# A change to a kernel

A Trainium2 kernel in raw Bass for eight cores. Each change is traced through the code before it is run; then its result is given, and at the end why.

## The inputs

From the reference program:

~~~python
D_MODEL = 1024
BATCH = 1
SEQ = 1024
DEPTH = 1
HEAD_DIM = 64
N_Q_HEADS = 8
N_KV_HEADS = 2
Q_PER_KV = N_Q_HEADS // N_KV_HEADS
ATTN_WIDTH = N_Q_HEADS * HEAD_DIM
KV_WIDTH = N_KV_HEADS * HEAD_DIM
WINDOW = 128
BLOCK = 128
ROPE_THETA = 500000.0
ROT_DIM = HEAD_DIM // 4
POOL_WINDOWS = (2, 4, 8, 16)
N_POOL_GROUPS = len(POOL_WINDOWS)
POOL_WIDTH = D_MODEL - ATTN_WIDTH
POOL_GROUP_WIDTH = POOL_WIDTH // N_POOL_GROUPS
MIX_WIDTH = ATTN_WIDTH + POOL_WIDTH
IN_PROJ_WIDTH = ATTN_WIDTH + 2 * KV_WIDTH + POOL_WIDTH
D_FF = 2816
FFN_RESIDUAL_WEIGHT = 0.5
LN_EPS = 1e-5
DEEPNORM_ALPHA = (2.0 * DEPTH) ** 0.25
DEEPNORM_BETA = (8.0 * DEPTH) ** -0.25
N_SUBLAYERS = 3
ADA_WIDTH = 3 * N_SUBLAYERS * D_MODEL
NEG_INF = -1e30
kernel_name = "hymba_swa_sink_multiscale_pool_macaron_deepnorm_adaln"
_drawn_inputs = setup_inputs
def setup_inputs(seed: int = 0) -> dict:
    key = jax.random.key(seed)
    ks = jax.random.split(key, 24)
    L, D = DEPTH, D_MODEL
    def nrm(k, shape, scale):
        return jax.random.normal(k, shape, jnp.float32) * scale
    v_cols = jnp.ones((IN_PROJ_WIDTH,), jnp.float32).at[
        ATTN_WIDTH + KV_WIDTH:ATTN_WIDTH + 2 * KV_WIDTH].set(DEEPNORM_BETA)
    return {
        "x": nrm(ks[0], (BATCH, SEQ, D), 1.0),
        "c": nrm(ks[1], (BATCH, D), 1.0),
        "w_ada": nrm(ks[2], (L, D, ADA_WIDTH), 0.1 * D ** -0.5),
        "b_ada": nrm(ks[3], (L, ADA_WIDTH), 0.01),
        "ffn1_w1": nrm(ks[4], (L, D, D_FF), D ** -0.5),
        "ffn1_w3": nrm(ks[5], (L, D, D_FF), D ** -0.5),
        "ffn1_w2": nrm(ks[6], (L, D_FF, D), DEEPNORM_BETA * D_FF ** -0.5),
        "ln1_g": 1.0 + nrm(ks[7], (L, D), 0.05),
        "ln1_b": nrm(ks[8], (L, D), 0.05),
        "w_in": nrm(ks[9], (L, D, IN_PROJ_WIDTH), D ** -0.5) * v_cols,
        "b_in": nrm(ks[10], (L, IN_PROJ_WIDTH), 0.01),
        "attn_sinks": nrm(ks[11], (L, N_Q_HEADS), 0.5),
        "w_pool": nrm(ks[12], (L, N_POOL_GROUPS, POOL_GROUP_WIDTH, POOL_GROUP_WIDTH), POOL_GROUP_WIDTH ** -0.5),
        "pool_scale": 1.0 + nrm(ks[13], (L, POOL_WIDTH), 0.1),
        "w_out": nrm(ks[14], (L, MIX_WIDTH, D), DEEPNORM_BETA * MIX_WIDTH ** -0.5),
        "b_out": nrm(ks[15], (L, D), 0.01),
        "ln2_g": 1.0 + nrm(ks[16], (L, D), 0.05),
        "ln2_b": nrm(ks[17], (L, D), 0.05),
        "ffn2_w1": nrm(ks[18], (L, D, D_FF), D ** -0.5),
        "ffn2_w3": nrm(ks[19], (L, D, D_FF), D ** -0.5),
        "ffn2_w2": nrm(ks[20], (L, D_FF, D), DEEPNORM_BETA * D_FF ** -0.5),
        "ln3_g": 1.0 + nrm(ks[21], (L, D), 0.05),
        "ln3_b": nrm(ks[22], (L, D), 0.05),
    }
def setup_inputs(seed=0):
    import zlib
    import numpy as np
    out = dict(_drawn_inputs(seed))
    spreads = {}
    factors = {'b_ada': 8.0, 'b_in': 21.408, 'attn_sinks': 30.059, 'b_out': 7.036}
    for name, (base, spread) in spreads.items():
        noise = np.random.default_rng([zlib.crc32(name.encode()), seed]).standard_normal(out[name].shape)
        drawn = base * np.exp(spread * noise) if base else spread * noise
        out[name] = __import__('jax').numpy.asarray(drawn.astype(out[name].dtype))
    for name, factor in factors.items():
        out[name] = (out[name] * factor).astype(out[name].dtype)
    return out
~~~

## The kernel

This version passes the check below. Parts that the changes do not touch are left out, as marked.

~~~python
import concourse.bass as bass
from concourse import mybir
from contextlib import ExitStack
NCORES = 8
P = 128
D = 1024
S = 1024
KC = D // P
H = 512
FF = 2816
BLOCKS = FF // (2 * P)
HEAD = 64
NH = 8
PER_KV = 4
IN_W = 1280
# ... lines 16 to 18 left out
PREV, OWN = 0, 1
ZA, ZB, ZC = BLOCKS, BLOCKS + 1, BLOCKS + 2
G0 = BLOCKS + 3
PANELS = G0 + BLOCKS
Z_COLS = {ZA: (0, 512), ZB: (512, 512), ZC: (1024, 256)}
Z_K, Z_V, Z_Q = 0, 128, 512
Z_POOL = (256, 384, 1024, 1152)
Z_PREV_W = 768
# ... lines 27 to 33 stand in the diff
LATE = (GT1, GT2, SH2, SC2, SH3, SC3, GT3)
GATES = (GT1, GT2, GT3)
PIECES = EARLY + 2 * len(LATE)
def unit_half(a):
# ... lines 38 to 57 stand in the diff
        order += [("w2", BLOCKS + b)] + ([("w", G0 + b + 5)] if b + 5 < BLOCKS else [])
        if b == BLOCKS - 4:
            order.append(("ada", ADA_END))
# ... lines 61 to 69 stand in the diff
NT = 578
U1, U2P, U2O, U3 = 0, 8, 12, 16
def above(eng, sem, n):
    if n > 0:
        eng.wait_ge(sem, n)
def layer(nc, t, o_out):
    f32, f32r, u32 = mybir.dt.float32, mybir.dt.float32r, mybir.dt.uint32
    ALU, ACT, AX = mybir.AluOpType, mybir.ActivationFunctionType, mybir.AxisListType
    cur = [(nc.sbuf_base + 31) // 32 * 32]
    def at(name, shape, dtype, offset=None):
        size = 4
        for x in shape[1:]:
            size *= x
        if offset is None:
            offset = cur[0]
            cur[0] += (size + 31) // 32 * 32
        return nc.alloc_sbuf_tensor_at(name, shape, dtype, offset=offset)
    raw_at = cur[0]
# ... lines 88 to 94 stand in the diff
    h = [at(f"h{i}", [P, D], f32) for i in range(2)]
    tmp = at("tmp", [P, D], f32)
    turned = tmp.rearrange("p (k n) -> p k n", n=P)
    gate = at("gate", [P, D], f32)
    c_row = at("c_row", [P, D], f32)
    c_one = tmp[0:1, :]
    g3_row, b3_row = (piece[(len(STREAM) - RAW) % RAW][:, i] for i in range(2))
    gated = at("gated", [P, 2, 2 * P], f32)
    halves_turned = (turned[:, 0:KC // 2], turned[:, KC // 2:KC])
    diagonal = (halves_turned, halves_turned, (gated.rearrange("p i (j n) -> p (i j) n", n=P), halves_turned[1]))
    gt_hi = [at(f"gt_hi{i}", [P, 2, P], f32r) for i in range(2)]
    gt_lo = [at(f"gt_lo{i}", [P, 2, P], f32r) for i in range(2)]
    tables = at("tables", [P, NT], f32)
    vec = at("vec", [P, NV], f32)
# ... lines 109 to 114 stand in the diff
    small = at("small", [P, 8 + 2 * 28 + KC], f32)
    warm = small[:, 5:6]
    mean_var, var_eps, half_pow, rstd = small[:, 0:2], small[:, 2:3], small[:, 3:4], small[:, 4:5]
    row_max, neg_max, sink_sh, sink_exp, row_sum, denom, recip = (
# ... lines 119 to 125 left out
    cur[0] = over
# ... lines 127 to 136 left out
    cur[0] = max(cur[0], end)
    assert cur[0] <= nc.sbuf_usable_end, (cur[0], nc.sbuf_usable_end)
    ident = tables[:, T_ID:T_ID + P]
    z = (z_prev, z_own)
    ctx = ExitStack()
    with ctx:
# ... lines 143 to 153 stand in the diff
        x_t, u32_ok, uh_ok, u_ready = sem("x_t"), sem("u32_ok"), sem("uh_ok"), sem("u_ready")
        up_done, silu_ok, g_ok, t_done, gh_ok, gl_ok, down_done = (sem(n) for n in (
            "up_done", "silu_ok", "g_ok", "t_done", "gh_ok", "gl_ok", "down_done"))
        part_done, gated_sum, ln_in, ln_stat, ln_mv, ln_var, ln_rstd, n_ok, nt_done = (sem(n) for n in (
            "part_done", "gated_sum", "ln_in", "ln_stat", "ln_mv", "ln_var", "ln_rstd", "n_ok", "nt_done"))
        z_done, z_ok, rope_part, rope_ok, kt_done, kt_ok, qt_done, qt_ok = (sem(n) for n in (
            "z_done", "z_ok", "rope_part", "rope_ok", "kt_done", "kt_ok", "qt_done", "qt_ok"))
        diff_done, diff_ok, pool_done, pooled_ok = (sem(n) for n in ("diff_done", "diff_ok", "pool_done", "pooled_ok"))
        sink_ok, sc_done, prev_ok, sel_ok, max_ok, neg_ok, sd_ok, exp_ok, den_ok, rec_ok, prob_ok = (sem(n) for n in (
            "sink_ok", "sc_done", "prev_ok", "sel_ok", "max_ok", "neg_ok", "sd_ok", "exp_ok", "den_ok", "rec_ok", "prob_ok"))
        pt_done, pt_ok, pv_done, attn_ok, turned_ok = (sem(n) for n in ("pt_done", "pt_ok", "pv_done", "attn_ok", "turned_ok"))
        res_t, res_ok, keep_ok = sem("res_t"), sem("res_ok"), sem("keep_ok")
        last_in, centred, out_ok, stored = sem("last_in"), sem("centred"), sem("out_ok"), sem("stored")
        UP, TR = 4, 6
# ... lines 168 to 170 left out
        def part_of(cols, bank):
            return ps[:, bank, 0:cols.stop - cols.start]
        NORM_BANKS = ((0, 1), (6, 7), (6, 7), (6, 7))
        RES_BANKS = {1: (6, 7), 2: (0, 1)}
        def step(e):
            if e < E2:
# ... lines 177 to 182 stand in the diff
                return z_done, {ZA: 2, ZB: 3, ZC: 5}[w]
            return up_done, E2 + w - G0 + 1
        def down_through(e):
            if e < E2 and GATINGS[e][0] == BLOCKS - 1:
                return part_done, PARTS_BEFORE[GATINGS[e][1] + 1]
            return down_done, e + 1 - sum(b == BLOCKS - 1 for b, _ in GATINGS[:e])
        def w2_used(v):
# ... lines 190 to 209 stand in the diff
        def _(sp):
            def load(n):
                kind, x = STREAM[n]
                if n >= RAW:
                    sp.wait_ge(*used(n - RAW))
                dst = raw[n % RAW]
                if kind == "ada":
                    dst, src = piece[n % RAW], t["ada"][x]
                elif kind == "wo":
                    src = t["w_out"][x]
                elif x < BLOCKS:
                    src = t["up"][0, x]
                elif x < G0:
                    src = t["w_in"][:, :, Z_COLS[x][0]:Z_COLS[x][0] + Z_COLS[x][1]]
# ... lines 224 to 253 stand in the diff
            sp.wait_ge(stored, 32)
        @block.gpsimd
        def _(pool):
            pool.memset(ones[:, :], 1.0).then_inc(ones_ok, 1)
            pool.memset(half_pow, -0.5).then_inc(ones_ok, 1)
            def rows(dst, name, landed):
                pool.dma_start(dst, t[name].broadcast_to([P, t[name].shape[1]])).then_inc(landed, 16)
            pool.wait_ge(ada_sum, EARLY * GROUPS)
# ... lines 262 to 272 left out
            pool.wait_ge(*used(len(STREAM) - RAW))
            rows(g3_row, "ln3_g", last_in)
            rows(b3_row, "ln3_b", last_in)
            power(3)
# ... lines 277 to 292 stand in the diff
            def up(e, k0=0, k1=KC, base=None):
                f, i, tile, w = step(e)
                if k0 == 0 and e >= 2:
                    pe.wait_ge(g_ok, e - 1)
                mm = panel_product(bank(e), w, tile, k0, k1, base, first=tile == PREV or f == 1)
                if k1 == KC:
                    mm.then_inc(up_done, 1)
                    return mm
            def gated_transposes(e):
                pe.wait_ge(g_ok, e + 1)
                if e >= 2:
                    pe.wait_ge(gl_ok, e - 1)
                if e in SPREAD_AT:
                    pe.wait_ge(gate_ok, 2 * SPREAD_AT[e][0] + SPREAD_AT[e][1] + 1)
                for j in range(2):
                    mm = pe.transpose(ps[:, TR + e % 2, j * P:(j + 1) * P], gated[:, e % 2, j * P:(j + 1) * P], ident)
                mm.then_inc(t_done, 1)
            def down(e):
# ... lines 311 to 316 stand in the diff
                    out = part_of(cols, at_bank)
                    for j in range(2):
                        pe.matmul(out, gt_hi[e % 2][:, j], w2_hi[s][:, j, cols], start=(i == 0 and j == 0), stop=False)
                        pe.matmul(out, gt_hi[e % 2][:, j], w2_lo[s][:, j, cols], start=False, stop=False)
                        mm = pe.matmul(out, gt_lo[e % 2][:, j], w2_hi[s][:, j, cols], start=False, stop=(last and j == 1))
                    if last:
                        mm.then_inc(part_done, 1)
                if not last:
                    mm.then_inc(down_done, 1)
# ... lines 326 to 329 left out
            def norm_transposes(l, tile):
                for k in range(KC):
                    if k % 4 == 0:
                        pe.wait_ge(n_ok, 2 * l + k // 4 + 1)
                    mm = pe.transpose(ps[:, NORM_BANKS[l][k // 4], k % 4 * P:(k % 4 + 1) * P], h[tile][:, k * P:(k + 1) * P], ident)
                    if k % 4 == 3:
                        mm.then_inc(nt_done, 1)
            def residual_transposes(l):
                for half in range(2):
                    pe.wait_ge(turned_ok, 8 * (l - 1) + 4 * half + 4)
                    for c in range(4):
                        mm = pe.transpose(ps[:, RES_BANKS[l][half], c * P:(c + 1) * P], turned[:, 4 * half + c], ident)
                    mm.then_inc(res_t, 1)
            pe.wait_ge(ones_ok, 2)
            pe.wait_ge(c_in, 16)
            for half in range(2):
                mm = pe.matmul(ps[:, TR + half], ones[0:1, :], c_one[:, half * H:(half + 1) * H], start=True, stop=True)
# ... lines 347 to 373 stand in the diff
            down(E2 - 1)
            pe.wait_ge(g_ok, E2)
            def project(w, tile, out, k0=0, k1=KC, base=None):
                mm = panel_product(ps[:, out, 0:width(w)], w, tile, k0, k1, base, first=tile == PREV or w == ZB)
                if k1 == KC:
                    mm.then_inc(z_done, 1)
            project(ZA, PREV, 4, 0, 6, U2P)
            pe.wait_ge(gl_ok, E2)
# ... lines 382 to 386 left out
            for tile in range(2):
                mm = pe.transpose(ps[:, 2, tile * P:(tile + 1) * P], z[tile][:, Z_K:Z_K + P], ident)
            mm.then_inc(kt_done, 1)
# ... lines 390 to 393 left out
            for c in range(PER_KV):
                mm = pe.transpose(ps[:, 3, c * P:(c + 1) * P], z_own[:, Z_Q + c * P:Z_Q + (c + 1) * P], ident)
            mm.then_inc(qt_done, 1)
            pe.wait_ge(z_ok, 1)
            project(ZC, OWN, 4)
            def out_product(part, ks, first, last):
# ... lines 400 to 406 stand in the diff
                return mm
            def scores(kv):
                rows = slice(kv * HEAD, (kv + 1) * HEAD)
                above(pe, sel_ok, kv)
                for c in range(PER_KV):
                    mm = pe.matmul(ps[:, c // 2, c % 2 * 2 * P:(c % 2 + 1) * 2 * P], q_t[rows, c],
                                   k_t[rows].rearrange("p t n -> p (t n)"), start=True, stop=True)
                mm.then_inc(sc_done, 1)
            def prob_transposes(kv):
                pe.wait_ge(prob_ok, kv + 1)
                for c in range(PER_KV):
                    mm = pe.transpose(ps[:, TR + kv, c * P:(c + 1) * P], probs[:, kv, c], ident)
                mm.then_inc(pt_done, 1)
            def values(kv):
                rows = slice(kv * HEAD, (kv + 1) * HEAD)
                pe.wait_ge(pt_ok, 2 * kv + 2)
                for tile in (OWN, PREV):
                    v = z[tile][:, Z_V + kv * HEAD:Z_V + (kv + 1) * HEAD]
                    mm = pe.matmul(ps[rows, 2], v, pt[:, tile].rearrange("p c n -> p (c n)"), start=(tile == OWN), stop=(tile == PREV))
# ... lines 426 to 472 left out
            gated_transposes(E2 + BLOCKS - 1)
            pe.wait_ge(res_ok, 4)
            spread(2, 1, 1)
            down(E2 + BLOCKS - 1)
        @block.scalar
# ... lines 478 to 489 stand in the diff
                    if v >= 2:
                        act.wait_ge(*w2_used(v - 2))
                act.activation(w2_hi[v % 2][:, j], w2_raw[v % 2][:, j], ACT.Copy).then_inc(w2h_ok, 1)
            def silu(e):
                act.wait_ge(up_done, e + 1)
                if e >= 2:
                    act.wait_ge(t_done, e - 1)
                act.activation(gated[:, e % 2], ps[:, UP + e % 2, 0:2 * P], ACT.Silu).then_inc(silu_ok, 1)
            def gated_high(e):
                act.wait_ge(t_done, e + 1)
                if e >= 2:
                    act.wait_ge(*down_through(e - 2))
                src = ps[:, TR + e % 2, 0:2 * P].rearrange("p (j n) -> p j n", j=2)
                act.activation(gt_hi[e % 2][:, :, :], src, ACT.Copy).then_inc(gh_ok, 1)
            def modulate(l):
                sub = 1 + l // 2
                act.wait_ge(coef_ok, 3 * sub)
                for k in range(KC):
                    if k % 4 == 0:
                        act.wait_ge(nt_done, 2 * l + k // 4 + 1)
                    act.activation(tmp[:, k * P:(k + 1) * P], ps[:, NORM_BANKS[l][k // 4], k % 4 * P:(k % 4 + 1) * P], ACT.Identity,
                                   bias=coef[:, sub, 1, k:k + 1], scale=coef[:, sub, 0, k:k + 1]).then_inc(u32_ok, 1)
            def residual(l):
                act.wait_ge(keep_ok, 5)
                act.wait_ge(u_ready, (U2O, U3)[l - 1] + KC // 2)
                for k in range(KC):
                    act.activation(turned[:, k], ps[:, NORM_BANKS[l][k // 4], k % 4 * P:(k % 4 + 1) * P], ACT.Identity,
                                   bias=keep[:, l - 1, 1, k:k + 1], scale=keep[:, l - 1, 0, k:k + 1]).then_inc(turned_ok, 1)
# ... lines 518 to 521 left out
            def diagonals(g, half):
# ... lines 523 to 528 left out
                for c in range(KC // 2):
                    k = unit * KC + KC // 2 * half + c
                    act.activation(diagonal[g][half][:, c], ident, ACT.Copy, scale=mods[:, k:k + 1]).then_inc(diag_ok, 1)
            def gate_store(g, half, bank):
# ... lines 533 to 535 left out
                act.activation(gate[:, half * H:(half + 1) * H], ps[:, bank], ACT.Copy,
                               scale=1.0 if GATES[g] == GT2 else 0.5).then_inc(gate_ok, 1)
            def spread_gate(e):
                if e in SPREAD_AT:
                    gate_store(*SPREAD_AT[e], TR + e % 2)
            def load_table(func):
                act.wait_ge(ones_ok, 2)
                act.activation(warm, ones[:, 0:1], func).then_inc(warm_ok, 1)
# ... lines 544 to 569 stand in the diff
                spread_gate(2 * i + 1)
                silu(2 * i + 1)
                for j in range(2):
                    w2_high(i + 1, j)
                if i == DIAGONALS_IN:
# ... lines 575 to 660 left out
        def _(dve):
            def w2_low(v, j0, j1):
                for j in range(j0, j1):
                    dve.wait_ge(w2h_ok, 2 * v + j + 1)
                    dve.tensor_tensor(w2_lo[v % 2][:, j], w2_raw[v % 2][:, j], w2_hi[v % 2][:, j].bitcast(f32), ALU.subtract).then_inc(w2l_ok, 1)
            def gate_product(e):
                dve.wait_ge(silu_ok, e + 1)
                dve.tensor_tensor(gated[:, e % 2], gated[:, e % 2], ps[:, UP + e % 2, 2 * P:4 * P], ALU.mult).then_inc(g_ok, 1)
            def gated_low(e):
                dve.wait_ge(gh_ok, e + 1)
                src = ps[:, TR + e % 2, 0:2 * P].rearrange("p (j n) -> p j n", j=2)
                dve.tensor_tensor(gt_lo[e % 2][:, :, :], src, gt_hi[e % 2][:, :, :].bitcast(f32), ALU.subtract).then_inc(gl_ok, 1)
# ... lines 673 to 694 stand in the diff
                dve.scalar_tensor_tensor(y, y, 1.0 if unit in GATES else 0.0, vec[:, V_BADA + b:V_BADA + b + GROUPS],
                                         ALU.add, ALU.add).then_inc(mod_ok, 2)
            def coefs(s):
                a, b = coef[:, s, 0], coef[:, s, 1]
                sh, sc = (mods[:, u * KC:(u + 1) * KC] for u in ((SH2, SC2), (SH3, SC3))[s - 1])
                g, beta = (vec[:, v:v + KC] for v in ((V_G1, V_B1), (V_G2, V_B2))[s - 1])
                dve.wait_ge(mod_ok, 2 * pieces_of((SC2, SC3)[s - 1]))
                dve.scalar_tensor_tensor(a, sc, 1.0, g, ALU.add, ALU.mult).then_inc(coef_ok, 1)
                dve.scalar_tensor_tensor(b, sc, 1.0, beta, ALU.add, ALU.mult).then_inc(coef_ok, 1)
                dve.wait_ge(coef_ok, 3 * s - 1)
                dve.tensor_tensor(b, b, sh, ALU.add).then_inc(coef_ok, 1)
            def keep_coefs(l):
                g, beta = (vec[:, v:v + KC] for v in ((V_G1, V_B1), (V_G2, V_B2))[l - 1])
                dve.tensor_scalar(keep[:, l - 1, 0], g, ALPHA, None, ALU.mult).then_inc(keep_ok, 1)
                if l == 2:
                    dve.tensor_scalar(keep[:, 1, 1], beta, ALPHA, None, ALU.mult).then_inc(keep_ok, 1)
                    return
                bias = small[:, 64:64 + KC]
                dve.wait_ge(mod_ok, 2 * pieces_of(GT2))
# ... lines 714 to 725 stand in the diff
                    x_h, x_l = u_hi[:, tile, 2 * pair:2 * pair + 2], u_lo[:, tile, 2 * pair:2 * pair + 2]
                    dve.wait_ge(u32_ok, KC * (l + 1) + 2 * pair + 2)
                    dve.tensor_copy(x_h, u).then_inc(uh_ok, 1)
                    dve.wait_ge(uh_ok, KC + KC // 2 * l + pair + 1)
                    dve.tensor_tensor(x_l, u, x_h.bitcast(f32), ALU.subtract).then_inc(u_ready, 1)
            def norm_stats(l):
                x = h[0] if l == 0 else h[1]
                dve.wait_ge(gate_ok, (2, 2, 4, 6)[l])
                dve.wait_ge(u_ready, (U2P, U2O, U3, U3 + KC // 2)[l])
                before = PARTS_BEFORE[l]
                for i, (cols, bank) in enumerate(PARTS[l]):
                    dve.wait_ge(part_done, before + i + 1)
                    dve.tensor_tensor(tmp[:, cols], part_of(cols, bank), gate[:, cols], ALU.mult).then_inc(gated_sum, 1)
                    dve.wait_ge(gated_sum, before + i + 1)
                    if l >= 2:
                        dve.wait_ge(res_ok, 2 * (l - 2) + cols.start // H + 1)
                        dve.tensor_tensor(x[:, cols], tmp[:, cols], h[0][:, cols], ALU.add).then_inc(ln_in, 1)
                    else:
                        dve.scalar_tensor_tensor(x[:, cols], x[:, cols], ALPHA, tmp[:, cols], ALU.mult, ALU.add).then_inc(ln_in, 1)
# ... lines 745 to 749 left out
                dve.tensor_scalar(var_eps, mean_var[:, 1:2], EPS, None, ALU.add).then_inc(ln_var, 1)
            def normalise(l):
                x = h[0] if l == 0 else h[1]
                dve.wait_ge(ln_rstd, l + 1)
# ... lines 754 to 787 stand in the diff
                gated_low(2 * i)
                for a in sums_in(i - 1)[1]:
                    ada_store(a)
                for a, g in sums[n // 4:n - n // 3]:
# ... lines 792 to 797 left out
                w2_low(i + 1, 0, 2)
            e = E2 - 4
            gate_product(e)
            low_part(dve, BLOCKS - 1, 0, 4)
# ... lines 802 to 808 stand in the diff
            dve.wait_ge(sinks_in, 16)
            dve.tensor_scalar(neg_sinks, sinks[:, 0:NH], -1.0, None, ALU.mult).then_inc(sink_ok, 1)
# ... lines 811 to 817 stand in the diff
            low_part(dve, ZA, 0, 2)
            gate_product(e + 3)
            normalise(0)
            low_part(dve, ZA, 2, 3)
            gated_low(e + 3)
# ... lines 823 to 829 stand in the diff
            def z_store(n):
                w, tile = ((ZA, PREV), (ZA, OWN), (ZB, OWN), (ZC, PREV), (ZC, OWN))[n]
                c0, cn = Z_COLS[w]
                dve.wait_ge(z_done, n + 1)
# ... lines 834 to 836 left out
                dve.tensor_tensor(z[tile][:, to:to + cn], ps[:, z_bank[n], 0:cn], b_in[:, c0:c0 + cn], ALU.add).then_inc(z_ok, 1)
# ... lines 838 to 934 left out
    tables = np.zeros((P, NT), np.float32)
# ... lines 936 to 947 left out
        c0 = T_ROPE + 2 * rot * tile
# ... lines 949 to 968 left out
    ada = v["w_ada"].T.reshape(9, KC, P, D)
    early = [np.concatenate([ada[u, 2 * q:2 * q + 2] for u in (SC1, SH1)]) for q in range(EARLY)]
    late = [ada[unit, GROUPS * half:GROUPS * (half + 1)] for unit, half in map(unit_half, range(EARLY, PIECES))]
    up, down = [], []
    for f in ("ffn1", "ffn2"):
        w1, w3 = (v[f + n].reshape(D, BLOCKS, 2 * P) for n in ("_w1", "_w3"))
        up.append(np.concatenate([w1, w3], axis=2).reshape(KC, P, BLOCKS, H).transpose(2, 1, 0, 3))
# ... lines 976 to 990 left out
    for core in range(NCORES):
        rows = np.stack([x[core - 1] if core else np.zeros_like(x[0]), x[core]])
        tables, window = _tables(core)
# ... lines 994 to 1000 left out
~~~

## The check

Each version is built for the chip and then run in the instruction-level simulator with its race detector on. The run must end, and the outputs must be finite and agree with the reference within bounds. A version can fail by a data race, a semaphore race, a deadlock, NaN or inf, wrong values, a read of memory that it has not written, or a refusal by the build. The simulator fills memory that was never written with NaN and refuses most reads of bytes that still belong to an earlier tile.

## Change 1, to the kernel above

~~~diff
--- before.py
+++ after.py
@@ -27,7 +27,9 @@
 GATINGS = [(b, tile) for b in range(BLOCKS - 2) for tile in (PREV, OWN)]
 GATINGS += [(b, tile) for tile in (PREV, OWN) for b in (BLOCKS - 2, BLOCKS - 1)]
 E2 = len(GATINGS)
-BUSY = range(1, BLOCKS - 2)
+FIRST = 3
+STAGES = KC
+BUSY = range(FIRST, BLOCKS - 2)
 GROUPS = H // P
 EARLY = 4
 SH1, SC1, GT1, SH2, SC2, GT2, SH3, SC3, GT3 = range(9)
@@ -38,20 +40,21 @@
     return LATE[(a - EARLY) // 2], (a - EARLY) % 2
 def pieces_of(unit):
     return EARLY + 2 * (LATE.index(unit) + 1)
-ADA_AHEAD = {2: (4,), 3: (5,), 4: (6, 7), 5: (8,), 6: (9, 10), 7: (11,), 8: (12, 13)}
-SUMS_IN = {2: 4, 3: 6, 4: 6, 5: 6, 6: 6, 7: 6, 8: 6}
-ADA_LAST, ADA_MIX, ADA_END = 14, (15, 16), 17
+ADA_AHEAD = {3: (4,), 4: (5, 6), 5: (7,), 6: (8, 9), 7: (10,), 8: (11, 12)}
+SUMS_IN = {3: 6, 4: 6, 5: 6, 6: 6, 7: 6, 8: 6}
+ADA_LAST, ADA_MIX, ADA_END = (13, 14), (15, 16), 17
 def sums_in(b):
     before, through = (sum(n for x, n in SUMS_IN.items() if x < b + y) for y in (0, 1))
     return [(EARLY + n // GROUPS, n % GROUPS) for n in range(before, through)], range(EARLY + before // GROUPS, EARLY + through // GROUPS)
-DIAGONALS_IN = 4
-SPREAD_AT = {11: (0, 0), 12: (0, 1)}
+DIAGONALS_IN = 6
+SPREAD_AT = {15: (0, 0), 16: (0, 1)}
 def stream():
-    order = [("ada", 0), ("ada", 1), ("ada", 2), ("w", 0), ("ada", 3), ("w", 1), ("w2", 0), ("w", 2), ("w2", 1)]
-    for b in BUSY:
+    order = [("w2", 1), ("w", FIRST), ("w2", 2)]
+    for b in range(FIRST - 1, BLOCKS - 2):
         ahead = [("ada", a) for a in ADA_AHEAD.get(b + 1, ())]
         order += ahead[:1] + [("w2", b + 1), ("w", b + 2)] + ahead[1:]
-    order += [("ada", ADA_LAST), ("w", ZA), ("w2", BLOCKS - 1), ("w", ZB), ("w", ZC)] + [("ada", a) for a in ADA_MIX]
+    order += [("ada", a) for a in ADA_LAST]
+    order += [("w", ZA), ("w2", BLOCKS - 1), ("w", ZB), ("w", ZC)] + [("ada", a) for a in ADA_MIX]
     order += [("wo", 0), ("wo", 1)] + [("w", w) for w in range(G0, G0 + 3)] + [("w2", BLOCKS), ("w2", BLOCKS + 1)]
     order += [("w", G0 + b) for b in range(3, 7)]
     for b in range(2, BLOCKS):
@@ -61,9 +64,8 @@
     return order
 RAW, HIGH = 6, 2
 ORDER = stream()
-STREAM = [what for what in ORDER if what[0] != "w2"]
+STREAM = [("stage", k) for k in range(STAGES)] + [what for what in ORDER if what[0] != "w2"]
 PLACE = {what: n for n, what in enumerate(STREAM)}
-QUARTERED = 6
 V_BADA, V_G1, V_B1, V_G2, V_B2, V_BOUT, V_PS = 0, 72, 80, 88, 96, 104, 112
 NV = 116
 T_ID, T_OWN, T_OWN_T, T_PREV_T, T_ROPE, T_FLAG, T_NEG = 0, 128, 256, 384, 512, 576, 577
@@ -88,7 +90,12 @@
     raw = [at(f"raw{s}", [P, KC, H], f32) for s in range(RAW)]
     piece = [at(f"piece{s}", [P, GROUPS, D], f32, raw_at + s * KC * H * 4) for s in range(RAW)]
     low = [at(f"low{s}", [P, KC, H], f32r, raw_at + s * KC * H * 4) for s in range(RAW)]
+    high_at = cur[0]
     high = [at(f"high{s}", [P, KC, H], f32r) for s in range(HIGH)]
+    s_ada = [at(f"s_ada{s}", [P, 2, D], f32, raw_at + s * KC * H * 4) for s in range(RAW)]
+    s_raw = [at(f"s_raw{s}", [P, FIRST, H], f32, raw_at + s * KC * H * 4 + 2 * D * 4) for s in range(RAW)]
+    s_low = [at(f"s_low{s}", [P, FIRST, H], f32r, raw_at + s * KC * H * 4 + 2 * D * 4) for s in range(RAW)]
+    s_high = [at(f"s_high{j}", [P, FIRST, H], f32r, high_at + j * 4 * H * 4) for j in range(2 * HIGH)]
     mixed = at("mixed", [P, KC, P], f32, cur[0])
     u_hi = at("u_hi", [P, 2, KC, P], f32r)
     u_lo = at("u_lo", [P, 2, KC, P], f32r)
@@ -109,6 +116,7 @@
     ones = at("ones", [P, P], f32)
     mods = at("mods", [P, 9 * KC], f32)
     coef = at("coef", [P, 3, 2, KC], f32)
+    base1 = at("base1", [P, 2, KC], f32)
     keep = at("keep", [P, 2, 2, KC], f32)
     sinks = at("sinks", [P, 2 * NH], f32)
     stats = at("stats", [P, 18], f32)
@@ -143,11 +151,13 @@
         ps = ctx.enter_context(nc.psum_tensor("ps", [P, 8, H], f32))
         def sem(name):
             return ctx.enter_context(nc.semaphore(name))
-        raw_in = [[sem(f"raw_in{s}_{q}") for q in range(GROUPS)] for s in range(RAW)]
+        raw_in = [sem(f"raw_in{s}") for s in range(RAW)]
+        s_w_in = [sem(f"s_w_in{s}") for s in range(RAW)]
         w2_in = [sem(f"w2_in{s}") for s in range(2)]
         vec_in, c_in, tables_in, x_in, sinks_in, mix_in = (sem(n) for n in ("vec_in", "c_in", "tables_in", "x_in", "sinks_in", "mix_in"))
         ones_ok, c_ok, warm_ok, c_spread = sem("ones_ok"), sem("c_ok"), sem("warm_ok"), sem("c_spread")
         high_ok, low_ok = sem("high_ok"), sem("low_ok")
+        base_ok, s_high_ok, s_low_ok, stage_done = sem("base_ok"), sem("s_high_ok"), sem("s_low_ok"), sem("stage_done")
         w2h_ok, w2l_ok = sem("w2h_ok"), sem("w2l_ok")
         ada_sum, mod_ok, coef_ok = sem("ada_sum"), sem("mod_ok"), sem("coef_ok")
         diag_ok, spread_done, gate_ok = sem("diag_ok"), sem("spread_done"), sem("gate_ok")
@@ -177,6 +187,8 @@
                 return 0, GATINGS[e][0], GATINGS[e][1], GATINGS[e][0]
             return 1, e - E2, OWN, G0 + e - E2
         def panel_used(w):
+            if w == FIRST - HIGH:
+                return stage_done, 2 * HIGH + 2
             if w < BLOCKS:
                 return up_done, GATINGS.index((w, OWN)) + 1
             if w < G0:
@@ -190,20 +202,23 @@
             return down_through(GATINGS.index((v, OWN)) if v < BLOCKS else E2 + v - BLOCKS)
         def used(n):
             kind, x = STREAM[n]
+            if kind == "stage":
+                return (stage_done, x + 1) if x < STAGES - 1 else (up_done, 2 * FIRST)
             return {"w": panel_used(x), "wo": (part_done, PARTS_BEFORE[2] + 1 + 2 * x), "ada": (ada_sum, GROUPS * (x + 1))}[kind]
-        def landed(eng, n, q):
-            if n < QUARTERED:
-                eng.wait_ge(raw_in[n % RAW][q], 16 * (n // RAW + 1))
-            else:
-                eng.wait_ge(raw_in[n % RAW][0], 16 * (n // RAW + 1))
+        def landed(eng, n):
+            eng.wait_ge(raw_in[n % RAW], 16 * (n // RAW + 1))
+        def high_of(w):
+            return high[(w + 1) % HIGH]
+        def parts_ready(w, q):
+            return 4 * (w - FIRST) + q + 1
         def width(w):
             return Z_COLS[w][1] if w in Z_COLS else H
         def low_part(eng, w, q0, q1):
             s = PLACE["w", w] % RAW
             for q in range(q0, q1):
-                eng.wait_ge(high_ok, 4 * w + q + 1)
+                eng.wait_ge(high_ok, parts_ready(w, q))
                 k, n = slice(2 * q, 2 * q + 2), width(w)
-                eng.tensor_tensor(low[s][:, k, 0:n], raw[s][:, k, 0:n], high[w % HIGH][:, k, 0:n].bitcast(f32),
+                eng.tensor_tensor(low[s][:, k, 0:n], raw[s][:, k, 0:n], high_of(w)[:, k, 0:n].bitcast(f32),
                                   ALU.subtract).then_inc(low_ok, 1)
         block = ctx.enter_context(nc.Block())
         @block.sync
@@ -224,30 +239,39 @@
                     dst = dst[:, :, 0:width(x)]
                 else:
                     src = t["up"][1, x - G0]
-                if n < QUARTERED:
-                    rows = src.shape[1] // GROUPS
-                    for q in range(GROUPS):
-                        part = slice(q * rows, (q + 1) * rows)
-                        sp.dma_start(dst[:, part], src[:, part]).then_inc(raw_in[n % RAW][q], 16)
-                else:
-                    sp.dma_start(dst[:, :, :], src).then_inc(raw_in[n % RAW][0], 16)
+                sp.dma_start(dst[:, :, :], src).then_inc(raw_in[n % RAW], 16)
             def load_w2(v):
                 if v == BLOCKS:
                     sp.wait_ge(pv_done, 2)
                 elif v >= 2 and v != BLOCKS + 1:
                     sp.wait_ge(*w2_used(v - 2))
                 sp.dma_start(w2_raw[v % 2][:, :, :], t["down"][v // BLOCKS, v % BLOCKS]).then_inc(w2_in[v % 2], 16)
+            def stage_ada(k):
+                if k >= RAW:
+                    sp.wait_ge(ada_sum, 2 * (k - RAW) + 2)
+                groups = slice(k % 2, GROUPS, 2)
+                sp.dma_start(s_ada[k % RAW][:, :, :], t["ada"][k // 2][:, groups]).then_inc(raw_in[k % RAW], 16)
+            def stage_panels(k):
+                if k >= RAW:
+                    sp.wait_ge(stage_done, k - RAW + 1)
+                sp.dma_start(s_raw[k % RAW][:, :, :], t["up"][0, 0:FIRST, :, k].rearrange("b p n -> p b n")).then_inc(s_w_in[k % RAW], 16)
             sp.dma_start(c_one, t["c"]).then_inc(c_in, 16)
+            stage_ada(0)
+            sp.dma_start(vec[:, :], t["vec"]).then_inc(vec_in, 16)
+            sp.dma_start(tables[:, :], t["tables"]).then_inc(tables_in, 16)
+            for tile in range(2):
+                sp.dma_start(h[tile][:, :], t["x_rows"][tile]).then_inc(x_in, 16)
+            for k in range(STAGES):
+                if k + 1 < STAGES:
+                    stage_ada(k + 1)
+                else:
+                    load_w2(0)
+                stage_panels(k)
             for kind, x in ORDER:
                 if kind == "w2":
                     load_w2(x)
-                    continue
-                load(PLACE[kind, x])
-                if (kind, x) == ("ada", 0):
-                    sp.dma_start(vec[:, :], t["vec"]).then_inc(vec_in, 16)
-                    sp.dma_start(tables[:, :], t["tables"]).then_inc(tables_in, 16)
-                    for tile in range(2):
-                        sp.dma_start(h[tile][:, :], t["x_rows"][tile]).then_inc(x_in, 16)
+                else:
+                    load(PLACE[kind, x])
             for half, cols in enumerate(halves):
                 sp.wait_ge(out_ok, half + 1)
                 sp.dma_start(o_out[:, cols], h[1][:, cols]).then_inc(stored, 16)
@@ -277,16 +301,16 @@
         @block.tensor
         def _(pe):
             def panel_product(out, w, tile, k0, k1, base=None, per=2, first=False, last=KC - 1):
-                hs, ls, n = w % HIGH, PLACE["w", w] % RAW, width(w)
+                w_h, w_l, n = high_of(w), low[PLACE["w", w] % RAW], width(w)
                 for k in range(k0, k1):
                     if k % 2 == 0 and first:
-                        pe.wait_ge(low_ok, 4 * w + k // 2 + 1)
+                        pe.wait_ge(low_ok, parts_ready(w, k // 2))
                     if base is not None and k % per == 0:
                         pe.wait_ge(u_ready, base + k // per + 1)
                     x_h, x_l = u_hi[:, tile, k], u_lo[:, tile, k]
-                    pe.matmul(out, x_h, high[hs][:, k, 0:n], start=(k == 0), stop=False)
-                    pe.matmul(out, x_h, low[ls][:, k, 0:n], start=False, stop=False)
-                    mm = pe.matmul(out, x_l, high[hs][:, k, 0:n], start=False, stop=(k == last))
+                    pe.matmul(out, x_h, w_h[:, k, 0:n], start=(k == 0), stop=False)
+                    pe.matmul(out, x_h, w_l[:, k, 0:n], start=False, stop=False)
+                    mm = pe.matmul(out, x_l, w_h[:, k, 0:n], start=False, stop=(k == last))
                 return mm
             def bank(e):
                 return ps[:, UP + e % 2]
@@ -311,6 +335,8 @@
                 f, i, tile, w = step(e)
                 v = BLOCKS * f + i
                 s, last = v % 2, i == BLOCKS - 1
+                if e < 2:
+                    pe.wait_ge(g_ok, 2 * e + 2)
                 pe.wait_ge(gl_ok, e + 1)
                 pe.wait_ge(w2l_ok, 2 * v + 2)
                 for cols, at_bank in PARTS[tile if f == 0 else 3]:
@@ -347,27 +373,50 @@
             mm.then_inc(c_spread, 1)
             pe.wait_ge(tables_in, 16)
             pe.wait_ge(x_in, 32)
-            for k in range(KC):
+            def x_transposes(k):
+                if k >= 4:
+                    pe.wait_ge(uh_ok, k - 3)
                 for tile in range(2):
-                    n = k % 2 * 2 + tile
-                    mm = pe.transpose(ps[:, k // 2, n * P:(n + 1) * P], h[tile][:, k * P:(k + 1) * P], ident)
-                if k % 2 == 1:
-                    mm.then_inc(x_t, 1)
-            for q in range(EARLY):
-                for tile in range(2):
-                    mm = panel_product(bank(tile), 0, tile, 2 * q, 2 * q + 2, U1, per=1, first=tile == PREV)
-                    if q == EARLY - 1:
-                        mm.then_inc(up_done, 1)
-            gated_transposes(0)
-            for e in range(2, E2):
+                    c0 = k % 2 * 2 * P + tile * P
+                    mm = pe.transpose(ps[:, TR + k % 4 // 2, c0:c0 + P], h[tile][:, k * P:(k + 1) * P], ident)
+                mm.then_inc(x_t, 1)
+            def stage(k, e):
+                s, j, p, tile = k % RAW, k % (2 * HIGH), e // 2, e % 2
+                x_h, x_l = u_hi[:, tile, k], u_lo[:, tile, k]
+                pe.matmul(ps[:, e], x_h, s_high[j][:, p], start=(k == 0), stop=False)
+                pe.matmul(ps[:, e], x_h, s_low[s][:, p], start=False, stop=False)
+                return pe.matmul(ps[:, e], x_l, s_high[j][:, p], start=False, stop=(k == STAGES - 1))
+            pe.wait_ge(c_ok, 1)
+            for k in range(4):
+                x_transposes(k)
+            for k in range(STAGES - 1):
+                pe.wait_ge(u_ready, k + 1)
+                pe.wait_ge(s_low_ok, k + 1)
+                for e in range(2 * FIRST):
+                    mm = stage(k, e)
+                mm.then_inc(stage_done, 1)
+                if k + 4 < STAGES:
+                    x_transposes(k + 4)
+            pe.wait_ge(u_ready, STAGES)
+            pe.wait_ge(s_low_ok, STAGES)
+            for e in range(2 * FIRST):
+                mm = stage(STAGES - 1, e)
+                mm.then_inc(up_done, 1)
+                if e in (2, 3):
+                    gated_transposes(e - 2)
+            for e in range(2 * FIRST - 2):
+                down(e)
+                if e + 2 < 2 * FIRST - 1:
+                    gated_transposes(e + 2)
+            for e in range(2 * FIRST, E2):
                 up(e, 0, 4)
                 gated_transposes(e - 1)
                 if e in SPREAD_AT:
                     pe.wait_ge(gl_ok, e - 1)
                     spread(*SPREAD_AT[e], TR + e % 2)
                 up(e, 4, KC)
-                if e == 2:
-                    down(0)
+                if e == 2 * FIRST:
+                    down(e - 2)
                 down(e - 1)
             gated_transposes(E2 - 1)
             norm_transposes(0, PREV)
@@ -400,7 +449,7 @@
                 cols, out = part[0], part_of(*part)
                 j = cols.start // H
                 n = PLACE["wo", j]
-                landed(pe, n, 0)
+                landed(pe, n)
                 for k in ks:
                     mm = pe.matmul(out, mixed[:, k], raw[n % RAW][:, k, cols.start - j * H:cols.stop - j * H],
                                    start=(first and k == ks[0]), stop=(last and k == ks[-1]))
@@ -478,12 +527,12 @@
         def _(act):
             def high_part(w, q0, q1):
                 n, width_w = PLACE["w", w], width(w)
-                if w >= HIGH and q0 == 0:
+                if q0 == 0:
                     act.wait_ge(*panel_used(w - HIGH))
                 for q in range(q0, q1):
-                    landed(act, n, q)
+                    landed(act, n)
                     k = slice(2 * q, 2 * q + 2)
-                    act.activation(high[w % HIGH][:, k, 0:width_w], raw[n % RAW][:, k, 0:width_w], ACT.Copy).then_inc(high_ok, 1)
+                    act.activation(high_of(w)[:, k, 0:width_w], raw[n % RAW][:, k, 0:width_w], ACT.Copy).then_inc(high_ok, 1)
             def w2_high(v, j):
                 if j == 0:
                     act.wait_ge(w2_in[v % 2], 16 * (v // 2 + 1))
@@ -544,26 +593,48 @@
             load_table(ACT.Silu)
             act.wait_ge(c_spread, 1)
             act.activation(c_row[:, :], ps[:, TR:TR + 2].rearrange("p b n -> p (b n)"), ACT.Silu).then_inc(c_ok, 1)
-            for q in range(EARLY):
-                act.wait_ge(mod_ok, 2 * (q + 1))
-                act.wait_ge(x_t, q + 1)
-                above(act, u_ready, 2 * q - 2)
-                for k in (2 * q, 2 * q + 1):
-                    act.activation(tmp[:, k % 4 * 2 * P:(k % 4 + 1) * 2 * P], ps[:, q, k % 2 * 2 * P:(k % 2 + 1) * 2 * P], ACT.Identity,
-                                   bias=coef[:, 0, 1, k:k + 1], scale=coef[:, 0, 0, k:k + 1]).then_inc(u32_ok, 1)
-                if q == 2:
-                    high_part(0, 0, 4)
-            high_part(1, 0, 4)
+            def first_input(k):
+                u = tmp[:, k % 4 * 2 * P:(k % 4 + 1) * 2 * P]
+                x = ps[:, TR + k % 4 // 2, k % 2 * 2 * P:(k % 2 + 1) * 2 * P]
+                act.wait_ge(mod_ok, k + 1)
+                act.wait_ge(x_t, k + 1)
+                above(act, u_ready, k - 3)
+                act.activation(u, x, ACT.Identity, bias=coef[:, 0, 1, k:k + 1], scale=coef[:, 0, 0, k:k + 1]).then_inc(u32_ok, 1)
+                act.activation(u_hi[:, :, k], x.rearrange("p (t n) -> p t n", t=2), ACT.Identity,
+                               bias=coef[:, 0, 1, k:k + 1], scale=coef[:, 0, 0, k:k + 1]).then_inc(uh_ok, 1)
+            def stage_high(k):
+                act.wait_ge(s_w_in[k % RAW], 16 * (k // RAW + 1))
+                above(act, stage_done, k - 2 * HIGH + 1)
+                act.activation(s_high[k % (2 * HIGH)][:, :, :], s_raw[k % RAW][:, :, :], ACT.Copy).then_inc(s_high_ok, 1)
+            for k in range(STAGES):
+                first_input(k)
+                if k == STAGES - 1:
+                    for j in range(2):
+                        w2_high(0, j)
+                stage_high(k)
             silu(0)
             silu(1)
             gated_high(0)
-            for j in range(2):
-                w2_high(0, j)
+            silu(2)
             gated_high(1)
+            silu(3)
             for j in range(2):
                 w2_high(1, j)
+            gated_high(2)
+            silu(4)
+            high_part(FIRST, 0, 2)
+            gated_high(3)
+            silu(5)
+            high_part(FIRST, 2, 4)
+            gated_high(4)
+            for j in range(2):
+                w2_high(2, j)
+            gated_high(5)
             for i in BUSY:
                 silu(2 * i)
+                if i == FIRST:
+                    for j in range(2):
+                        w2_high(i, j)
                 high_part(i + 1, 0, 2)
                 gated_high(2 * i)
                 high_part(i + 1, 2, 4)
@@ -673,22 +744,13 @@
             def ada(a, g0=0, g1=GROUPS):
                 n = PLACE["ada", a]
                 for g in range(g0, g1):
-                    if a < EARLY:
-                        out = coef[:, 0, g // 2, 2 * a + g % 2:2 * a + g % 2 + 1]
-                    else:
-                        k = unit_half(a)[0] * KC + GROUPS * unit_half(a)[1] + g
-                        out = mods[:, k:k + 1]
-                    landed(dve, n, g)
+                    k = unit_half(a)[0] * KC + GROUPS * unit_half(a)[1] + g
+                    out = mods[:, k:k + 1]
+                    landed(dve, n)
                     row = piece[n % RAW][:, g]
                     dve.scalar_tensor_tensor(row, row, 1.0, c_row[:, :], ALU.mult, ALU.mult, accum_out=out).then_inc(ada_sum, 1)
             def ada_store(a):
                 dve.wait_ge(ada_sum, GROUPS * (a + 1))
-                if a < EARLY:
-                    for x, (unit, plus) in enumerate(((SC1, 1.0), (SH1, 0.0))):
-                        b = V_BADA + unit * KC + 2 * a
-                        y = coef[:, 0, x, 2 * a:2 * a + 2]
-                        dve.scalar_tensor_tensor(y, y, plus, vec[:, b:b + 2], ALU.add, ALU.add).then_inc(mod_ok, 1)
-                    return
                 unit, half = unit_half(a)
                 b = unit * KC + GROUPS * half
                 y = mods[:, b:b + GROUPS]
@@ -714,12 +776,30 @@
                 dve.tensor_tensor(bias, mods[:, GT2 * KC:(GT2 + 1) * KC], vec[:, V_BOUT:V_BOUT + KC], ALU.mult).then_inc(keep_ok, 1)
                 dve.wait_ge(keep_ok, 4)
                 dve.scalar_tensor_tensor(keep[:, 0, 1], beta, ALPHA, bias, ALU.mult, ALU.add).then_inc(keep_ok, 1)
-            def first_input(k):
+            def stage_sums(k):
+                dve.wait_ge(raw_in[k % RAW], 16 * (k // RAW + 1))
+                for x in range(2):
+                    row = s_ada[k % RAW][:, x]
+                    dve.scalar_tensor_tensor(row, row, 1.0, c_row[:, :], ALU.mult, ALU.mult,
+                                             accum_out=coef[:, 0, x, k:k + 1]).then_inc(ada_sum, 1)
+                if k == 0:
+                    dve.wait_ge(vec_in, 16)
+                    for x, (unit, plus) in enumerate(((SC1, 1.0), (SH1, 0.0))):
+                        b = V_BADA + unit * KC
+                        dve.tensor_scalar(base1[:, x], vec[:, b:b + KC], plus, None, ALU.add).then_inc(base_ok, 1)
+                    dve.wait_ge(base_ok, 2)
+                y = coef[:, 0, :, k]
+                dve.wait_ge(ada_sum, 2 * (k + 1))
+                dve.tensor_tensor(y, y, base1[:, :, k], ALU.add).then_inc(mod_ok, 1)
+            def first_low(k):
                 u = tmp[:, k % 4 * 2 * P:(k % 4 + 1) * 2 * P].rearrange("p (t n) -> p t n", t=2)
                 dve.wait_ge(u32_ok, k + 1)
-                dve.tensor_copy(u_hi[:, :, k], u).then_inc(uh_ok, 1)
                 dve.wait_ge(uh_ok, k + 1)
                 dve.tensor_tensor(u_lo[:, :, k], u, u_hi[:, :, k].bitcast(f32), ALU.subtract).then_inc(u_ready, 1)
+            def stage_low(k):
+                dve.wait_ge(s_high_ok, k + 1)
+                dve.tensor_tensor(s_low[k % RAW][:, :, :], s_raw[k % RAW][:, :, :], s_high[k % (2 * HIGH)][:, :, :].bitcast(f32),
+                                  ALU.subtract).then_inc(s_low_ok, 1)
             def input_parts(l, tile):
                 for pair in range(KC // 2):
                     u = tmp[:, 2 * pair * P:(2 * pair + 2) * P].rearrange("p (k n) -> p k n", k=2)
@@ -754,34 +834,37 @@
                 for cols in halves:
                     dve.tensor_scalar(x[:, cols], x[:, cols], mean_var[:, 0:1], rstd, ALU.subtract, ALU.mult).then_inc(n_ok, 1)
             dve.wait_ge(c_ok, 1)
-            ada(0)
-            dve.wait_ge(vec_in, 16)
-            ada_store(0)
-            for q in (1, 2):
-                ada(q, 0, 2)
-                first_input(2 * q - 2)
-                first_input(2 * q - 1)
-                ada(q, 2, 4)
-                ada_store(q)
-            first_input(4)
-            first_input(5)
-            low_part(dve, 0, 0, 4)
-            ada(3)
-            ada_store(3)
-            first_input(6)
-            first_input(7)
-            low_part(dve, 1, 0, 2)
+            stage_sums(0)
+            stage_sums(1)
+            for k in range(STAGES):
+                first_low(k)
+                if k == STAGES - 1:
+                    w2_low(0, 0, 2)
+                stage_low(k)
+                if k + 2 < STAGES:
+                    stage_sums(k + 2)
             gate_product(0)
-            low_part(dve, 1, 2, 4)
             gate_product(1)
             gated_low(0)
-            w2_low(0, 0, 2)
+            gate_product(2)
             gated_low(1)
+            gate_product(3)
             w2_low(1, 0, 2)
+            gated_low(2)
+            gate_product(4)
+            low_part(dve, FIRST, 0, 2)
+            gated_low(3)
+            gate_product(5)
+            low_part(dve, FIRST, 2, 4)
+            gated_low(4)
+            w2_low(2, 0, 2)
+            gated_low(5)
             for i in BUSY:
                 sums = sums_in(i)[0]
                 n = len(sums)
                 gate_product(2 * i)
+                if i == FIRST:
+                    w2_low(i, 0, 2)
                 low_part(dve, i + 1, 0, 2)
                 for a, g in sums[:n // 4]:
                     ada(a, g, g + 1)
@@ -802,7 +885,7 @@
             gated_low(e)
             for a in sums_in(BLOCKS - 3)[1]:
                 ada_store(a)
-            ada(ADA_LAST, 0, 2)
+            ada(ADA_LAST[0], 0, 3)
             coefs(1)
             keep_coefs(2)
             keep_coefs(1)
@@ -811,7 +894,8 @@
             gate_product(e + 1)
             w2_low(BLOCKS - 1, 0, 2)
             gated_low(e + 1)
-            ada(ADA_LAST, 2, 4)
+            ada(ADA_LAST[0], 3, 4)
+            ada(ADA_LAST[1], 0, 4)
             gate_product(e + 2)
             norm_stats(0)
             gated_low(e + 2)
@@ -823,7 +907,8 @@
             low_part(dve, ZA, 3, 4)
             input_parts(0, PREV)
             norm_stats(1)
-            ada_store(ADA_LAST)
+            for a in ADA_LAST:
+                ada_store(a)
             normalise(1)
             low_part(dve, ZB, 0, 1)
             z_bank = (4, 0, 1, 5, 4)
~~~

### Trace

1. The diff in order.
- Constants: `FIRST = 3`, `STAGES = KC` (8), `BUSY` from 3; schedules `ADA_AHEAD`, `SUMS_IN`, `ADA_LAST`, `DIAGONALS_IN`, `SPREAD_AT`; `stream()` reordered; `STREAM` begins with 8 stages; `QUARTERED` removed.
- SBUF views: `s_ada`, `s_raw`, `s_low` over the raw slots, `s_high` over `high`; new `base1`.
- Semaphores: flat `raw_in`, and `s_w_in`, `base_ok`, `s_high_ok`, `s_low_ok`, `stage_done`.
- Helpers: `panel_used`, `used`, `landed`, `high_of`, `parts_ready`, `low_part`.
- Sync: `stage_ada`, `stage_panels`, whole-panel loads.
- PE: `panel_product` slots; the `g_ok` wait in `down`; new `x_transposes` in banks 6 and 7; `stage` in banks 0 to 5; new prologue.
- `landed(pe, n)`.
- ACT: `high_part`, `first_input`, `stage_high`, prologue.
- DVE: `ada`, `stage_sums`, `first_low`, `stage_low`, prologue, tail placement of late sums.

2. Do the staged views overlap? `s_ada` takes 2·1024·4 = 8192 bytes of a 16384-byte slot. `s_raw` starts at +8192 and takes 3·512·4 = 6144, ending at 14336. `s_high` has stride 8192 and size 6144, so views 0 and 1 lie in `high[0]`, and 2 and 3 in `high[1]`. `s_low` coincides with `s_raw` as an in-place low part. No overlap arises.

3. Counts of the stream. `SUMS_IN` totals 36 = nine pieces, 4 to 12, and `ADA_LAST` supplies 13 and 14. The stages give 8·2 = 16 sums, which equals `EARLY * GROUPS`, so the `ada_sum` totals still fit. `("w", 3)` has n = 8, slot 2, and waits on `used(2)` = `stage_done` 3. n = 13 waits on stage 7 through `up_done` 6. `stage_ada(6)` waits for `ada_sum` 2, and `stage_panels(6)` for `stage_done` 1. These close.

4. Reuse of `high`. `high_of(3)` is `high[0]`. Stages 4 and 5 are the last users of `s_high` 0 and 1, and `panel_used(1)` is `stage_done, 6`. Panel 4 goes to `high[1]` and waits for `up_done` 6, after stages 6 and 7. `parts_ready(3, 0)` is 1, matching the first `high_ok` and `low_ok` increments. This holds.

5. Can the stages start, and does each wait have its increment? `stage_sums(0)` and `(1)` give `mod_ok` 1 and 2; `first_input(k)` waits for `mod_ok` k+1 and `x_t` k+1. PE issues four x transposes first, then stage 0 waits for `u_ready` 1 and `s_low_ok` 1. `x_transposes(4)` waits for `uh_ok` 1. `stage_high(4)` waits for `stage_done` 1. The last stage does not increment `stage_done`, leaving 7, and no wait asks for more. No cycle.

6. The x transposes share banks. `TR + k % 4 // 2` puts k = 0 and 1 in bank 6, at columns 0:256 and 256:512. `x_t` now rises after each k. Can ACT read k = 0 while PE writes k = 1? `first_input(0)` needs only `x_t` 1, `mod_ok` 1; `x_transposes(1)` has no wait, because k < 4. Nothing orders the read of bank 6 against that write. The Trainium skill's PSUM page says that disjoint columns of one bank and quadrant still collide. In time `mod_ok` 1 probably comes well after the transposes, so this is possible rather than sure.

7. Which banks hold the six first products? `stage` writes `ps[:, e]` for e = 0 to 5, starting at k = 0 and stopping at k = 7. The consumers are unchanged: `silu(e)` reads `ps[:, UP + e % 2, 0:2 * P]`, and `gate_product(e)` reads `ps[:, UP + e % 2, 2 * P:4 * P]`, with `UP, TR = 4, 6`. Does any new line redirect e < 6? The hunk offsets before and after `silu` are both +49, and around `gate_product` both +71, so neither moved or changed. Product 0 is in bank 0, and its consumers read bank 4. The same goes for 1 (bank 1 against 5), 2 (2 against 4) and 3 (3 against 5). Only e = 4 and 5 match.

8. What does `silu(0)` read? It waits for `up_done` 1, from stage 7, e = 0. Bank 4 then holds product 4 summed over k = 0 to 6. Is it racing product 4's last update? PE after e = 2 runs `gated_transposes(0)`, waiting for `g_ok` 1, and after e = 3 runs `gated_transposes(1)`, waiting for `g_ok` 2. Both come before e = 4 writes bank 4. So the reads for e = 0 and 1 are ordered, though they take the wrong tile and block.

9. Is `silu(2)` ordered too? It reads bank 4 after `up_done` 3 and `t_done` 1. Both are met once e = 2 and `gated_transposes(0)` finish. PE reaches stage 7, e = 4, after `g_ok` 2, which comes from `gate_product(1)` and does not depend on `silu(2)`. On ACT the order is `silu(0)`, `silu(1)`, `gated_high(0)`, `silu(2)`; PE has no wait between `gated_transposes(1)` and the writes of e = 4 and 5. The ACT read of bank 4, columns 0:256, and PE's write of all 512 columns of bank 4 are therefore unordered. `gate_product(2)` reads bank 4, columns 256:512, after `silu_ok` 3, with the same gap. `silu(3)` and `gate_product(3)` read bank 5; `up_done` 4 and `t_done` 2 do not order them against the e = 5 write.

10. Does the new `down` wait cover it? `pe.wait_ge(g_ok, 2 * e + 2)` makes `down(0)` wait for two gate products and `down(1)` for four. It comes after the e = 4 and e = 5 stage products in program order, so it cannot order those writes against `silu(2)` or `silu(3)`. It would protect banks 0 to 3, which the consumers do not read.

11. Remaining drain of the prologue. `down(0)` to `down(3)` interleave with transposes 2, 3 and 4; the loop at e = 6 runs `gated_transposes(5)`, `down(4)` and `down(5)`. `silu(5)` needs `t_done` 4, from `gated_transposes(3)` after `down(1)`. `w2_high(2)` needs `down_done` 2, which `down(1)` gives. The order has no deadlock, so the run reaches the bad accesses.

12. Forecast. The bank mismatch is certain on every schedule: gated products 0 to 3 take the wrong bank. Before the outputs are compared, the unordered ACT and DVE reads of banks 4 and 5 against PE's last stage products should be reported. The bank 6 sharing of step 6 is a further possible conflict. A data race is expected as the first failure, with wrong values as the alternative.

Verdict before the run: it fails with a data race (chance of passing: 3 in 100).

### Result

The version failed with a data race.

~~~text
PsumBankConflict: PSUM bank conflict (core 0): Activation READ(ps) and the earlier PE WRITE(ps) both use PSUM bank 6, partitions 0-31, and nothing orders them: the earlier instruction is PE instruction #6 and engine Activation is only synchronized with PE instructions through #4.
Prior Instruction I-313 :  PE Matmult out=[dt.float32@ps_set+3456:[[4096, 128], [1, 128]]] in=[dt.float32@tables_104_set:[[578, 128], [1, 128]], dt.float32@h1_95_set+128:[[1024, 128], [1, 128]]] start_tensor_calc=True stop_tensor_calc=True is_transpose=True tile_size=(128, 128) tile_position=(0, 0)  update:S[x_t]++1
Current Instruction I-2142 : ACT Activation wait:S[x_t]>=1 out=[dt.float32@tmp_96_set:[[1024, 128], [1, 256]]] in=[dt.float32@ps_set+3072:[[4096, 128], [1, 256]], dt.float32@coef_108_set+8:[[48, 128], [1, 1]], dt.float32@coef_108_set:[[48, 128], [1, 1]], 0] func=ActivationFunctionType.Identity  update:S[u32_ok]++1
~~~

## Trying a fix

Step 6 found this: the ACT read at `ps_set+3072` after `x_t` 1 meets `x_transposes(1)` at +3456, both bank 6. Waits must cover whole pairs, including the `uh_ok` reuse wait. Step 7's mismatch also needs repair: `silu` and `gate_product` must read banks 0 to 5.

~~~diff
--- before.py
+++ after.py
@@ -179,4 +179,6 @@
         PARTS = [list(zip(cols, banks)) for cols, banks in ((halves, (0, 1)), (halves, (2, 3)), (parts, (4, 5, 1)), (halves, (2, 3)))]
         PARTS_BEFORE = [sum(len(p) for p in PARTS[:l]) for l in range(5)]
+        def gating_bank(e):
+            return e if e < 2 * FIRST else UP + e % 2
         def part_of(cols, bank):
             return ps[:, bank, 0:cols.stop - cols.start]
@@ -376,5 +378,5 @@
             def x_transposes(k):
                 if k >= 4:
-                    pe.wait_ge(uh_ok, k - 3)
+                    pe.wait_ge(uh_ok, k // 2 * 2 - 2)
                 for tile in range(2):
                     c0 = k % 2 * 2 * P + tile * P
@@ -544,5 +546,5 @@
                 if e >= 2:
                     act.wait_ge(t_done, e - 1)
-                act.activation(gated[:, e % 2], ps[:, UP + e % 2, 0:2 * P], ACT.Silu).then_inc(silu_ok, 1)
+                act.activation(gated[:, e % 2], ps[:, gating_bank(e), 0:2 * P], ACT.Silu).then_inc(silu_ok, 1)
             def gated_high(e):
                 act.wait_ge(t_done, e + 1)
@@ -598,5 +600,5 @@
                 x = ps[:, TR + k % 4 // 2, k % 2 * 2 * P:(k % 2 + 1) * 2 * P]
                 act.wait_ge(mod_ok, k + 1)
-                act.wait_ge(x_t, k + 1)
+                act.wait_ge(x_t, k // 2 * 2 + 2)
                 above(act, u_ready, k - 3)
                 act.activation(u, x, ACT.Identity, bias=coef[:, 0, 1, k:k + 1], scale=coef[:, 0, 0, k:k + 1]).then_inc(u32_ok, 1)
@@ -737,5 +739,5 @@
             def gate_product(e):
                 dve.wait_ge(silu_ok, e + 1)
-                dve.tensor_tensor(gated[:, e % 2], gated[:, e % 2], ps[:, UP + e % 2, 2 * P:4 * P], ALU.mult).then_inc(g_ok, 1)
+                dve.tensor_tensor(gated[:, e % 2], gated[:, e % 2], ps[:, gating_bank(e), 2 * P:4 * P], ALU.mult).then_inc(g_ok, 1)
             def gated_low(e):
                 dve.wait_ge(gh_ok, e + 1)
~~~

Each ACT read waits for both transposes of its bank, and banks 6 and 7 are rewritten only after both reads of a pair. `first_input(4)` now needs `x_transposes(5)`, which follows stage 1; `first_input(6)` needs stage 3. Neither closes a cycle. Products 0 to 5 are read where they were written, as the `g_ok` waits in `down` suppose. The left-out `PARTS` banks, likely 0 to 3, are the main remaining risk. Chance of passing: 82 in 100.

The patched version passed the check.

The run confirms that the race on bank 6 is gone and that the outputs agree; the patched version was not run on a chip. The patch cures the fault and keeps the staging. It gives up reading after a single k, although `x_t` still rises after each k: `first_input(0)` waits for both transposes of its pair, and `first_input(4)` for `x_transposes(5)`. The shorter `uh_ok` wait and the old bank index were not run alone. The forecast calls the `PARTS` banks left out, but the patch's first hunk prints them: banks 0 and 1 for tile `PREV` and banks 2 and 3 for tile `OWN` of the first sublayer. So `down(0)` writes banks 0 and 1 after `g_ok` 2, and `down(1)` writes banks 2 and 3 after `g_ok` 4, when the patched readers of those banks are done.

## Why change 1 failed

The rule is from the Trainium skill's PSUM page and the message: two engines' accesses to one bank and quadrant must be ordered, even at different columns. Before the change `x_t` rose only on odd k, after the whole bank was written, and each pair had its own bank `k // 2`, never reused by a later pair.

The second fault breaks a plain rule: a consumer must read the bank its product was written to. Before the change both sides used `UP + e % 2`.

The page gives error 1004 and wrong reads for such collisions, so an actual overlap in bank 6 would harm a chip; whether the timing overlaps was not run. The wrong bank index would give wrong values on any timing.

The trace in hindsight. The forecast was right. Step 6 holds the reported pair, with its bank, columns and missing order. Step 12 is false in its ranking: it expected reads of banks 4 and 5 first and called bank 6 "a further possible conflict"; bank 6 was reported first. Step 6's `mod_ok` timing remark is a guess and supplies no order. Step 10's "It would protect banks 0 to 3" holds: the `PARTS` line in the patch's context gives those banks. Step 8's "wrong tile" is false: banks 4 and 5 hold block 2 for the same tile as the product each consumer wants, so only the block is wrong.

The trace missed the short `uh_ok` wait. In the failing version `x_transposes(4)` waited for 1 while ACT could still read k = 1 in bank 6, and `x_transposes(6)` waited for 3 while ACT could still read k = 3 in bank 7.

The second fault of steps 7 to 9 follows from the code, but no run reported it. The patched version mends it through `gating_bank(e)` in `silu` and `gate_product`.

To carry over. When transposes that share a PSUM bank are signalled one by one instead of together, check every reader's wait against all writes to that bank, including the wait before the bank is reused. When products move to new banks, also check the bank index in each consumer.
